# A change to a kernel

A Trainium2 kernel in raw Bass. Each change is traced through the code before it is run; then its result is given, and at the end why.

## The inputs

From the reference program:

~~~python
D_MODEL = 1024
BATCH = 1
SEQ = 256
DEPTH = 2
CTX_LEN = 256
GRID_W = 64
N_MIXERS = 3
NORM_EPS = 1e-6
F32 = jnp.float32
RW_HEAD = 64
RW_HEADS = D_MODEL // RW_HEAD
RW_DECAY_LORA = max(32, int(round(1.8 * D_MODEL ** 0.5 / 32)) * 32)
RW_AAA_LORA = max(32, int(round(1.8 * D_MODEL ** 0.5 / 32)) * 32)
RW_MV_LORA = max(32, int(round(1.3 * D_MODEL ** 0.5 / 32)) * 32)
RW_GATE_LORA = max(32, int(round(0.6 * D_MODEL ** 0.8 / 32)) * 32)
RW_LN_EPS = 64e-5
HY_ORDER = 2
HY_SHORT = 3
HY_EMB = 33
HY_BANDS = (HY_EMB - 1) // 2
HY_FILTER_HIDDEN = 64
HY_INNER_MLPS = 2
HY_FAST_DECAY = 0.3
HY_SLOW_DECAY = 1.5
HY_TARGET = 1e-2
MLA_HEADS = 16
MLA_NOPE = 64
MLA_ROPE = 32
MLA_V = 64
MLA_Q_LORA = 384
MLA_KV_LORA = 256
MLA_SCALE = (MLA_NOPE + MLA_ROPE) ** -0.5
MLA_Q_BLOCK = 128
ROPE_BASE = 10000.0
MOE_GROUPS = 4
MOE_PER_GROUP = 8
MOE_EXPERTS = MOE_GROUPS * MOE_PER_GROUP
MOE_TOPK = 2
MOE_HIDDEN = 512
MOE_ROWS = 256
~~~

The reference program's inputs, by name, type and shape:

~~~text
x: float32 [1, 256, 1024]
c: float32 [1, 1024]
ctx: float32 [1, 256, 1024]
c_ctx: float32 [1024]
ada_w: float32 [2, 1024, 6144]
ada_b: float32 [2, 6144]
norm_g: float32 [2, 2, 1024]
final_g: float32 [1024]
rw_mix: float32 [1, 6, 1024]
rw_wrkv: float32 [1, 3, 1024, 1024]
rw_wo: float32 [1, 1024, 1024]
rw_w0: float32 [1, 2, 1024]
rw_w1: float32 [1, 2, 1024, 64]
rw_w2: float32 [1, 2, 64, 1024]
rw_a0: float32 [1, 2, 1024]
rw_a1: float32 [1, 2, 1024, 64]
rw_a2: float32 [1, 2, 64, 1024]
rw_g1: float32 [1, 1024, 160]
rw_g2: float32 [1, 160, 1024]
rw_kk: float32 [1, 1024]
rw_ka: float32 [1, 1024]
rw_rk: float32 [1, 16, 64]
rw_lnw: float32 [1, 1024]
rw_lnb: float32 [1, 1024]
rw_v0: float32 [0, 1024]
rw_v1: float32 [0, 1024, 32]
rw_v2: float32 [0, 32, 1024]
hy_w_in: float32 [1, 1024, 3072]
hy_b_in: float32 [1, 3072]
hy_conv_w: float32 [1, 3, 3072]
hy_conv_b: float32 [1, 3072]
hy_f_w1: float32 [1, 33, 64]
hy_f_b1: float32 [1, 64]
hy_f_freq: float32 [1, 64]
hy_f_wi: float32 [1, 2, 64, 64]
hy_f_bi: float32 [1, 2, 64]
hy_f_w3: float32 [1, 64, 4096]
hy_skip: float32 [1, 2, 1024]
hy_w_out: float32 [1, 1024, 1024]
hy_b_out: float32 [1, 1024]
mla_w_down: float32 [0, 1024, 672]
mla_q_norm: float32 [0, 384]
mla_kv_norm: float32 [0, 256]
mla_w_uq: float32 [0, 384, 1536]
mla_w_ukv: float32 [0, 256, 2048]
mla_w_o: float32 [0, 1024, 1024]
moe_router: float32 [2, 1024, 36]
moe_router_b: float32 [2, 36]
moe_w_gate: float32 [2, 32, 1024, 512]
moe_w_up: float32 [2, 32, 1024, 512]
moe_w_down: float32 [2, 32, 512, 1024]
~~~

## The kernel

This version passes the check below. Parts that the changes do not touch are left out, as marked.

~~~python
import math
from contextlib import ExitStack
import numpy as np
import concourse.bass as bass
from concourse import mybir
F32 = mybir.dt.float32
I32 = mybir.dt.int32
U32 = mybir.dt.uint32
ALU = mybir.AluOpType
ACT = mybir.ActivationFunctionType
AX = mybir.AxisListType
P = 128
D = 1024
L = 256
KT = D // P
TT = L // P
NORM_EPS = 1e-6
EXPERTS, GROUPS, PER_GROUP, HIDDEN = 32, 4, 8, 512
CAP = 64
HK = HIDDEN // P
EXTRA = 12
MORE = 4
# ... lines 23 to 31 left out
    half, q, k = r % 64, r // 64, np.arange(64)[None, :]
# ... lines 33 to 44 left out
    at, cols = {}, 0
    for name, m in parts.items():
        at[name] = cols
        cols += m.shape[1]
    return at, np.concatenate([np.asarray(m, np.float32) for m in parts.values()], 1)
CONST_AT, CONST_ARRAY = constants()
N_CONST = CONST_ARRAY.shape[1]
class Shared:
    def __init__(self, nc, ctx, arena_cols):
        self.nc, self.ctx = nc, ctx
        self.const = ctx.enter_context(nc.sbuf_tensor("const", [P, N_CONST], F32))
        self.x_res = ctx.enter_context(nc.sbuf_tensor("x_res", [P, TT, D], F32))[:, :, :]
        self.cond = ctx.enter_context(nc.sbuf_tensor("cond", [P, KT], F32))[:, :]
        self.arena = ctx.enter_context(nc.sbuf_tensor("arena", [P, arena_cols], F32))
        self.banks = ctx.enter_context(nc.psum_tensor("banks", [P, 8, 512], F32))
        self.psum = [self.banks[:, b] for b in range(8)]
        self.cols = arena_cols
        self.at = 0
        self.sems = []
    def c(self, name, width=P, rows=P):
        return self.const[0:rows, CONST_AT[name]:CONST_AT[name] + width]
# ... lines 66 to 69 left out
        for _ in range(count):
# ... lines 71 to 75 left out
    def take(self, *shape):
        n = int(np.prod(shape))
        assert self.at + n <= self.cols, (self.at, n, self.cols)
        v = self.arena[:, self.at:self.at + n]
        self.at += n
        names = " ".join(f"a{i}" for i in range(len(shape)))
        if len(shape) > 1:
            v = v.rearrange(f"p ({names}) -> p {names}", **{f"a{i}": s for i, s in enumerate(shape)})
        return v
FIRST = 2 * D
# ... lines 86 to 88 left out
        self.s, self.ins, self.scale, self.shift = s, ins, scale, shift
        self.raw, self.sig, self.cond = s.take(2, KT), s.take(2, KT), s.take(KT, 32)
        self.w = [low[:, t * FIRST:(t + 1) * FIRST] for t in range(6)] + [s.take(FIRST) for _ in range(KT - 6)]
        self.bias, self.row = s.take(512), s.take(512)
# ... lines 93 to 144 left out
class LaterModulation:
    PIECES = 3
    HALF = KT // 2
    def __init__(self, s, ins, mods):
        self.s, self.ins, self.mods = s, ins, mods
        self.cond = s.take(KT, 32)
        self.w = [s.take(512) for _ in range(self.HALF)]
        self.acc, self.bias, self.row = s.take(P), s.take(P), s.take(P)
# ... lines 153 to 168 left out
        piece, half = divmod(k, 2)
# ... lines 170 to 181 left out
        piece, half = divmod(k, 2)
# ... lines 183 to 194 left out
CH = D // P
HALF_DECAY = math.exp(-0.5)
C = 64
STEPS = TOK // C
HALF = STEPS // 2
class RwkvTensors:
    def __init__(self, s):
        s.at = 0
# ... lines 203 to 207 left out
        self.chv = s.take(9, CH)
        self.after = s.at
# ... lines 210 to 214 left out
        self.gate = s.arena[:, self.heads:self.heads + D]
        self.tmp = [s.arena[:, (CH + TT) * D + k * 512:(CH + TT) * D + (k + 1) * 512] for k in range(2)]
        s.at = s.cols - (2 * L + 3 * L + HALF * P + TT * P + 8 + TOK)
# ... lines 218 to 221 left out
        s.at = self.until
# ... lines 223 to 228 left out
        at = slice(n * P, (n + 1) * P)
# ... lines 230 to 237 left out
        at = slice(n * P, (n + 1) * P)
# ... lines 239 to 241 left out
    s.at = r.after
    hT = s.take(KT * 2, L + 2)
# ... lines 244 to 255 left out
    sc, sh, ng, edge = s.take(2, KT), s.take(2, KT), s.take(KT), s.take(KT, 2)
    stat = s.take(4)
    first = FirstModulation(s, ins, s.arena[:, 0:6 * FIRST], sc, sh)
    assert s.at <= r.until
    const_in, ctx_in, x_in, vec_in, rows_in, w_in, a_in, g_in = (s.sem(n) for n in
        ("const_in", "ctx_in", "x_in", "vec_in", "chrow_in", "lora_w_in", "lora_a_in", "lora_g_in"))
    sq_done, var_done, root_done, xn_ready = s.sem("sq_done"), s.sem("var_done"), s.sem("root1"), s.sem("xn_ready")
    turned, raw_act, raw_dve = s.sem("turned"), s.sem("raw_act"), s.sem("raw_dve")
    diff_ready, scale_ready, diff_scaled, tile_ready = s.sem("diff_ready"), s.sem("scale_ready"), s.sem("diff_scaled"), s.sem("tile_ready")
    chv_done, mixed, folded = s.sem("chv_done"), s.sem("mixed"), s.sem("folded")
# ... lines 266 to 273 left out
    def turned_bank(t):
        return s.psum[t if t else 1]
# ... lines 276 to 284 left out
    with nc.Block(name="rwkv_inputs", no_gpsimd_drain=True) as block:
        @block.sync
        def _(sp):
            sp.dma_start(ctxn, ins["ctx"].rearrange("b (i p) d -> p (b i) d", p=P)).then_inc(ctx_in, 16)
            sp.dma_start(s.x_res, ins["x"].rearrange("b (i p) d -> p (b i) d", p=P)).then_inc(x_in, 16)
            first.load_conditions(sp)
            sp.dma_start(s.const[:, :], ins["const"]).then_inc(const_in, 16)
            first.load_weights(sp)
            for z in range(2):
                sp.dma_start(w1[:, :, z], ins["rw_w1"][0, z].rearrange("(p t) r -> p t r", t=KT)).then_inc(w_in, 16)
            for z in range(2):
                sp.dma_start(a1[:, :, z], ins["rw_a1"][0, z].rearrange("(p t) r -> p t r", t=KT)).then_inc(a_in, 16)
            sp.dma_start(g1, ins["rw_g1"][0].rearrange("(p t) r -> p t r", t=KT)).then_inc(g_in, 16)
            r.load_first(sp, ins, 0)
            r.load_values(sp, ins, 0)
# ... lines 300 to 422 left out
        def _(pool):
            pool.wait_ge(w_in, 32)
            pool.wait_ge(vec_in, 2 * 16)
            pool.tensor_tensor(w1m, w1.rearrange("p t a b -> p t (a b)"), mix[:, which["w"]].unsqueeze(2).to_broadcast([P, KT, 2 * RW_LORA]), ALU.mult)
            pool.drain()
            pool.sem_inc(folded, 1)
SLOTS = 3 * STEPS
BLK = HALF * 2
# ... lines 431 to 470 left out
        self.first_bank, self.banks = first_bank, banks
# ... lines 472 to 484 left out
INVERSE = BankUses(inverse_order(), 2, 3, lambda name: name[0] in "zp")
def rwkv_heads(s, r, experts, ins, mods):
    nc = s.nc
    s.at = r.heads
# ... lines 489 to 502 left out
    PR = s.take(2, 2, HALF, 3 * C)
# ... lines 504 to 510 left out
    prod, part = s.take(64), s.take(64)
# ... lines 512 to 531 left out
     yvar, yroot, yn_ready, o_done) = (s.sem(n) for n in names)
# ... lines 533 to 550 left out
        at = j * C if j < HALF else L + (j - HALF) * 2 * C
        return AR[par][z][:, at:at + C]
    def r_of(par, z, j):
        at = L + (j - HALF) * 2 * C + C
        return AR[par][z][:, at:at + C]
    def ar_of(par, z, j):
        at = L + (j - HALF) * 2 * C
# ... lines 558 to 573 left out
    with nc.Block(name="rwkv_heads", no_gpsimd_drain=True) as block:
        @block.sync
        def _(sp):
            wo_rows = ins["rw_wo"][0].rearrange("(m p) n -> p m n", p=P)
            for m in ROUNDS[:-1]:
                n = m + 1
                if 0 <= m < CH:
                    later.load(sp, m, 0, open_done, open_dve)
                for slot in range(SLOTS):
                    if slot == 9 and 0 <= n and n + 1 < CH:
                        sp.wait_ge(open_done, OPEN.done(n, "rg"))
                        r.load_first(sp, ins, n + 1)
                    if slot == 13 and 0 <= n and n + 1 < CH:
                        sp.wait_ge(open_done, OPEN.done(n, "v"))
                        r.load_values(sp, ins, n + 1)
                    if 0 <= m < CH and slot in (3, 8, 12, 15, 19):
                        later.load(sp, m, (3, 8, 12, 15, 19).index(slot) + 1, open_done, open_dve)
                    if m == CH - 2 and slot in (2, 6, 14, 18):
                        h = (2, 6, 14, 18).index(slot)
                        if h == 0:
                            sp.wait_ge(open_done, OPEN.done(CH - 1, "k"))
                        if h == 2:
                            sp.wait_ge(open_done, OPEN.done(CH - 1, "v"))
                        sp.dma_start(r.wo[:, 2 * h:2 * h + 2], wo_rows[:, 2 * h:2 * h + 2]).then_inc(r.wo_in[h], 16)
                    if m == CH - 1 and slot == 2:
                        sp.dma_start(r.x, ins["x"].rearrange("b (i p) d -> p (b i) d", p=P)).then_inc(r.x_in, 16)
                    if m == CH - 1 and slot == 6:
                        sp.wait_ge(later.row_out, 16 * (later.PIECES + 1))
                        sp.dma_start(r.gate, mods[0, 0, 2 * D:3 * D].partition_broadcast(P)).then_inc(r.gate_in, 16)
            later.store(sp, CH - 1, later.PIECES - 1, open_dve)
            sp.wait_ge(y_ready, HALF * CH)
            sp.wait_ge(later.row_out, 16 * later.PIECES * CH)
            experts.load_rows(sp, ins, mods)
            for n in range(FIRST_UNITS[0]):
                experts.load_unit(sp, ins, n, [0, 1])
        @block.gpsimd
        def _(pool):
            def level_masks(n, half):
                pool.wait_ge(mask_ready, 2 * n + half + 1)
                if (n, half) != (0, 0):
                    pool.wait_ge(inv_done, INVERSE.done(*((n, "z2c") if half else (n - 1, "z2l"))))
                src = PR[:, half, :, :, 2 * C:3 * C].rearrange("p h j t -> p (h j) t")
                pool.tensor_tensor(M1, src, mask("lev1", BLK), ALU.mult)
                pool.tensor_tensor(M2, src, mask("lev2", BLK), ALU.mult)
                pool.drain()
                pool.sem_inc(m_ready, 1)
            def faded_state(m, j):
                pool.wait_ge(h_ready, STEPS * m + j + 1)
                pool.tensor_tensor(Hf, H, fade[m % 2][:, :, j:j + 1].to_broadcast([P, 2, C]), ALU.mult).then_inc(hf_ready, 1)
            for m in ROUNDS:
                n = m + 1
                for j in range(STEPS):
                    if 0 <= m < CH and j < STEPS - 1:
                        faded_state(m, j)
                    if 0 <= n < CH and j in (2, STEPS - 1):
                        level_masks(n, j // (STEPS - 1))
            experts.scale_router(pool)
# ... lines 631 to 1446 left out
FIXED, HOT = 4, 4
MOVABLE = EXPERTS - FIXED
WIDE_STEPS = (FIXED + HOT) // 2
# ... lines 1450 to 1456 left out
FIRST_UNITS = (6, 4)
# ... lines 1458 to 1476 left out
class ExpertTensors:
    def __init__(self, s, layer):
# ... lines 1479 to 1484 left out
        at = [b * self.large + k * self.unit for b in blocks for k in range(2)] + [self.tail, self.work]
# ... lines 1486 to 1488 left out
        s.at = 5 * self.large
# ... lines 1490 to 1494 left out
        s.at = self.routing + 5 * MORE * EXPERTS + 2 * TT * MORE * EXPERTS
        self.sc, self.sh, self.ng = s.take(KT), s.take(KT), s.take(KT)
        self.small = s.at
        self.shift_wide = s.arena[:, s.at:s.at + KT * P].rearrange("p (k q) -> p k q", k=KT)
        sem = lambda n: s.nc.alloc_semaphore(name=f"{layer}_{n}")
        self.block_in = [sem(f"block_in{k}") for k in range(SLOTS_OF)]
        self.vec_in, self.router_in, self.gate_in = sem("vec_in"), sem("router_in"), sem("gate_in")
# ... lines 1502 to 1504 left out
    def load_rows(self, sp, ins, mods):
        by_tile = lambda v: v.rearrange("(p t) -> p t", t=KT)
        sp.dma_start(self.sc, by_tile(self.mod_row(mods, 4))).then_inc(self.vec_in, 16)
        sp.dma_start(self.sh, by_tile(self.mod_row(mods, 3))).then_inc(self.vec_in, 16)
        sp.dma_start(self.ng, by_tile(ins["norm_g"][self.layer, 1])).then_inc(self.vec_in, 16)
        sp.dma_start(self.router, ins["moe_router"][self.layer].rearrange("(p t) n -> p t n", t=KT)).then_inc(self.router_in, 16)
        sp.dma_start(self.router_b, ins["moe_router_b"][self.layer].partition_broadcast(P)).then_inc(self.router_in, 16)
# ... lines 1512 to 1528 left out
        src, tiles = {"gate": ("moe_w_gate", KT), "up": ("moe_w_up", KT), "down": ("moe_w_down", HK)}[kind]
        return ins[src].rearrange("l e (p t) n -> l e p (t n)", t=tiles)[self.layer, e]
    def load_unit(self, sp, ins, n, of):
        _, kind, part, cut, slot, _, _ = self.units[n]
        if cut:
            size = self.unit // 4
            for j, e in enumerate(of):
                rows = self.rows(ins, kind, e)[:, part * size:(part + 1) * size]
                sp.dma_start(self.ring[slot][:, j * size:(j + 1) * size], rows).then_inc(self.block_in[slot], 16)
        else:
            sp.dma_start(self.ring[slot], self.rows(ins, kind, of[part])).then_inc(self.block_in[slot], 16)
    def weights(self, n):
        _, kind, _, cut, slot, _, _ = self.units[n]
# ... lines 1542 to 1545 left out
def expert_layer(s, experts, ins, mods, hyena=None, fil=None):
# ... lines 1547 to 1549 left out
    sc, sh, ng = experts.sc, experts.sh, experts.ng
    s.at = experts.large
    hx = s.take(TT, D)
    assert s.at == experts.work
    raw = s.take(KT, TT, P)
    s.at = experts.work + experts.unit
# ... lines 1556 to 1558 left out
    s.at = experts.last
    acc = s.take(TT, D)
    rows_b = s.take(D)
    s.at = experts.routing
# ... lines 1563 to 1566 left out
    prod = s.take(MORE * EXPERTS)
# ... lines 1568 to 1570 left out
    s.at = experts.routing + (2 * KT + 1) * (GROUPS + EXPERTS)
    const_b = s.take(GROUPS + EXPERTS)
    s.at = experts.small
# ... lines 1574 to 1576 left out
    hT = s.take(HK, P)
# ... lines 1578 to 1589 left out
    tmp = s.take(TT, EXPERTS)
# ... lines 1591 to 1609 left out
    vec_in, router_in, gate_in = experts.vec_in, experts.router_in, experts.gate_in
    squares_done, var_done, root_done = s.sem(q + "squares"), s.sem(q + "var"), s.sem(q + "root")
# ... lines 1612 to 1619 left out
    silu_ready, h_ready, hT_done, hT_ready = s.sem(q + "silu"), s.sem(q + "h"), s.sem(q + "hTd"), s.sem(q + "hT")
    y_ready, scat_done = s.sem(q + "y"), s.sem(q + "scat")
# ... lines 1622 to 1624 left out
    with nc.Block(name=f"experts{experts.layer}", no_gpsimd_drain=True) as block:
        @block.sync
        def _(sp):
# ... lines 1628 to 1633 left out
            for n in range(SLOTS_OF, N_UNITS):
                step, used = units[n][0], units[n][6]
                if step >= FIXED // 2 and step != now:
                    now = step
                    first, count = (2 * step - FIXED, 2) if step < WIDE_STEPS else (HOT + 4 * (step - WIDE_STEPS), 4)
# ... lines 1639 to 1800 left out
        def turned_rows(eng, tiles, i):
            eng.wait_ge(gath_done, i + 1)
            for k in tiles:
                src = (X0, X1)[k // 4][:, k % 4 * P:(k % 4 + 1) * P]
# ... lines 1805 to 1818 left out
        def _(act):
# ... lines 1820 to 1835 left out
            for t in range(TT):
                act.activation(glog[:, t, 4:8], glog[:, t, 0:4], ACT.Exp, bias=small[:, t, 3:4],
                               accum_out=small[:, t, 4:5])
# ... lines 1839 to 1875 left out
        def select_step(dve, i):
            if i < FIXED // 2:
                slots, weights, first, count = slot_of, weight_of, 2 * i, 2
            elif i < WIDE_STEPS:
                slots, weights, first, count = moved_slot, moved_weight, 2 * i - FIXED, 2
            else:
                slots, weights, first, count = moved_slot, moved_weight, HOT + 4 * (i - WIDE_STEPS), 4
# ... lines 1883 to 1891 left out
        def _(dve):
# ... lines 1893 to 1967 left out
            def rank_experts():
                mine, theirs = (key.unsqueeze(k).to_broadcast([P, MOVABLE, MOVABLE]) for k in (2, 1))
                back = iota[:, 1:MOVABLE + 1]
# ... lines 1971 to 2065 left out
        def _(pool):
            for k in range(4):
                c = slice(k % 2 * 512, (k % 2 + 1) * 512)
                pool.wait_ge(gated, k + 1)
                pool.tensor_tensor(s.x_res[:, k // 2, c], s.x_res[:, k // 2, c], acc[:, k // 2, c], ALU.add)
            pool.drain()
            pool.sem_inc(added, 1)
# ... lines 2073 to 2099 left out
class HyenaTensors:
    SLOTS = 2
    def __init__(self, s, experts):
        self.ring = s.arena[:, experts.large * 2:experts.large * 3].rearrange("p (b t n) -> p b t n", b=2, t=KT)
        s.at = experts.unit
        first = s.take(2, 2, D)
        s.at = experts.work
        second = s.take(2, D)
        self.even, self.both = s.take(2, 256), s.take(2, TT, 256)
# ... lines 2109 to 2111 left out
        s.at = experts.tail
        self.khat = [[first[:, 0], first[:, 1]], [s.take(2, D), second]]
# ... lines 2114 to 2116 left out
        self.fwd = [self.hc[:, o + n * 512:o + (n + 1) * 512].rearrange("p (i f) -> p i f", i=2) for n in range(2)]
# ... lines 2118 to 2120 left out
        self.sc, self.sh, self.ng = s.take(KT), s.take(KT), s.take(KT)
        self.skip, self.norm = s.take(16), s.take(16)
        self.rows, self.rows2 = s.take(P), s.take(P)
        self.f_w3, self.window = self.khat[1]
        sem = lambda n: s.nc.alloc_semaphore(name="hy_" + n)
        self.hc_in, self.w_in, self.vec_in, self.rows_in = sem("hc_in"), sem("w_in"), sem("vec_in"), sem("rows_in")
        self.ring_in = [sem(f"ring_in{k}") for k in range(self.SLOTS)]
    def load_ring(self, sp, ins, b):
        src = ins["hy_w_in"][0].rearrange("(p t) n -> p t n", t=KT)
        sp.dma_start(self.ring[:, b % self.SLOTS], src[:, :, b * 512:(b + 1) * 512]).then_inc(self.ring_in[b % self.SLOTS], 16)
    def load_small(self, sp, ins, mods):
        sp.dma_start(self.sc, mods[1, 0, D:2 * D].rearrange("(p t) -> p t", t=KT)).then_inc(self.vec_in, 16)
        sp.dma_start(self.sh, mods[1, 0, 0:D].rearrange("(p t) -> p t", t=KT)).then_inc(self.vec_in, 16)
        sp.dma_start(self.ng, ins["norm_g"][1, 0].rearrange("(p t) -> p t", t=KT)).then_inc(self.vec_in, 16)
# ... lines 2135 to 2139 left out
SINES = 3
class HyenaFilter:
# ... lines 2142 to 2148 left out
        self.banks = s.psum[2:4]
        self.pair = s.banks[:, 2:4]
    @staticmethod
    def unit(k):
        od, q = divmod(k - SINES, 4)
# ... lines 2154 to 2158 left out
    def load(self, act, ins):
# ... lines 2160 to 2167 left out
        for od in range(2):
            act.dma_start(hy.f_w3[od * FH:(od + 1) * FH], ins["hy_f_w3"][0, :, od * 2 * D:(od + 1) * 2 * D].rearrange("r (a n) -> r a n", a=2)).then_inc(self.f3_in, 16)
        act.dma_start(hy.window[:, 1], ins["hy_deltas"].partition_broadcast(P)).then_inc(self.delta_in, 16)
    def multiply(self, pe, k):
# ... lines 2172 to 2183 left out
        else:
            q, od = self.unit(k)
# ... lines 2186 to 2201 left out
    def activate(self, act, ins, k):
        hy = self.hy
        if k < SINES:
            act.wait_ge(self.arg_done, k + 1)
            rows_of = slice(0, P if k == 2 else FH)
            act.activation(hy.hd[rows_of, :], hy.arg[rows_of, :], ACT.Sin).then_inc(self.hd_ready, 1)
        else:
            q, od = self.unit(k)
            u = k - SINES
            if k == SINES:
                act.wait_ge(self.delta_in, 16)
                for i in range(TT):
                    act.activation(hy.window[:, i], hy.window[:, 1], ACT.Exp, scale=hy.minus_t[:, i:i + 1]).then_inc(self.win_ready, 1)
            act.wait_ge(self.spec_done, u + 1)
            act.activation(hy.even, self.pair[:, :, 0:256], ACT.Copy).then_inc(self.even_ready, 1)
            act.activation(hy.both, hy.both, ACT.Abs).then_inc(self.mag_ready, 1)
    def combine(self, dve, k):
        hy = self.hy
        if k < SINES:
            dve.wait_ge(self.f_done, k + 1)
            at = slice(0, P if k == 2 else FH)
# ... lines 2223 to 2235 left out
        q, od = self.unit(k)
        u, c = k - SINES, slice(q * 256, (q + 1) * 256)
# ... lines 2238 to 2244 left out
        dve.tensor_tensor(hy.both[:, 0], h0, h1, ALU.add)
        dve.tensor_tensor(hy.both[:, 1], h0, h1, ALU.subtract)
        dve.drain()
        dve.sem_inc(self.taps_ready, 1)
        dve.wait_ge(self.even_ready, u + 1)
        for part in range(2):
            a, b = hy.even[:, part], self.pair[:, part, 256:512]
            dve.tensor_tensor(hy.khat[od][part][:, 0, c], a, b, ALU.add)
            first, second = ((a, b), (b, a))[part]
            dve.tensor_tensor(hy.khat[od][part][:, 1, c], first, second, ALU.subtract)
        dve.wait_ge(self.mag_ready, u + 1)
        dve.tensor_tensor(hy.both[:, 0], hy.both[:, 0], hy.both[:, 1], ALU.max)
        dve.drain()
        dve.sem_inc(self.abs_ready, 1)
        dve.wait_ge(self.abs_done, u + 1)
        m = od * CH + 2 * q
# ... lines 2261 to 2266 stand in the diff
    SLOTS = hy.SLOTS
    win_ring = [hy.ring[:, k] for k in range(SLOTS)]
    fwd, khat = hy.fwd, hy.khat
    sc, sh, ng, skip, norm = hy.sc, hy.sh, hy.ng, hy.skip, hy.norm
    rows, rows2 = hy.rows, hy.rows2
    s.at = experts.large
    tmp = s.take(2, D)
    s.at = experts.work + 2 * D
# ... lines 2275 to 2281 stand in the diff
    assert s.at <= 2 * experts.large
    s.at = 3 * experts.large
    u = s.take(BLK, L)
    hT = s.take(KT, L)
    big = s.take(2, 2, 2, D)
    assert s.at == 5 * experts.large
    vt = s.take(TT, D)
    halves = s.take(2 * D)
    assert s.at <= experts.tail
    vhat, prod = big[:, 0], big[:, 1]
    gate, b_out = tmp[:, 0], tmp[:, 1]
    w_out = hy.ring.rearrange("p b t n -> p (b t n)").rearrange("p (m n) -> p m n", m=CH)
    half_a, half_b = (halves[:, k * D:(k + 1) * D].rearrange("p (f n) -> p f n", f=2) for k in range(2))
    S = lambda n: s.sem("hy_" + n)
    vec_in, rows_in, ring_in = hy.vec_in, hy.rows_in, hy.ring_in
    inv_in = S("inv_in")
    def by_parity(v):
        return v.rearrange("p (j i) -> p i j", i=2)
    def split(v):
        return v.rearrange("p (i j) -> p i j", i=2)
    chv_done, chv_read = S("chv_done"), S("chv_read")
    sq_done, var_done, root_done, xn_ready, xnT_done, hT_ready, scale_ready = (S(n) for n in
        ("sq", "var", "root", "xn", "xnT", "hT", "scale"))
    in_done, up_ready, u_ready = S("in_done"), S("up_ready"), S("u_ready")
# ... lines 2306 to 2320 stand in the diff
                b, q = divmod(n, 4)
                k, l = b % SLOTS, b // SLOTS
                if q == 0:
                    pe.wait_ge(ring_in[k], l * 16 + 16)
                pe.wait_ge(up_ready, n + 1)
                for t in range(KT):
# ... lines 2327 to 2332 stand in the diff
            s.keep_warm(pe, s.psum[0], 4)
            pe.wait_ge(xn_ready, TT)
            for t in range(KT):
                if t == KT - 1:
                    pe.wait_ge(chv_read, 1)
                for i in range(TT):
                    mm = pe.transpose(s.psum[t][:, i * P:(i + 1) * P], vt[:, i, t::KT], s.c("ident"))
                mm.then_inc(xnT_done, 1)
# ... lines 2341 to 2456 stand in the diff
                if m == 0:
                    pe.wait_ge(wout_in[0], 16)
                for k in range(4):
                    out_product(m, k)
            pe.wait_ge(wout_in[1], 16)
            for k in range(4):
                for m in range(CH // 2, CH):
                    if k == 0:
                        pe.wait_ge(y_ready, 9 + m)
                    mm = out_product(m, k)
                mm.then_inc(o_done, 1)
            experts.const_row(pe, s.psum[0])
        @block.gpsimd
        def _(pool):
# ... lines 2471 to 2527 stand in the diff
                    dve.drain()
                    dve.tensor_tensor(part, part, gate[:, c], ALU.mult)
                    dve.drain()
                    dve.tensor_tensor(s.x_res[:, i, c], s.x_res[:, i, c], part, ALU.add)
def final_norm(s, ins, out):
    nc = s.nc
    s.at = 0
    g = s.take(D)
    junk = s.take(D)
    y = s.take(TT, D)
    stat = s.take(2)
    g_in, sq_done, var_done, root_done, y_ready, y_out = (s.sem("fin_" + n) for n in ("g", "sq", "var", "root", "y", "out"))
    with nc.Block(name="final_norm", no_gpsimd_drain=True) as block:
        @block.sync
        def _(sp):
            sp.dma_start(g, ins["final_g"].partition_broadcast(P)).then_inc(g_in, 16)
            dst = out[0].rearrange("(i p) d -> i p d", p=P)
            for i in range(TT):
                sp.wait_ge(y_ready, i + 1)
                sp.dma_start(dst[i], y[:, i]).then_inc(y_out, 16)
            sp.wait_ge(y_out, 16 * TT)
        @block.scalar
        def _(act):
            for i in range(TT):
                act.activation(junk, s.x_res[:, i], ACT.Square, accum_out=stat[:, i:i + 1])
                act.drain()
            act.sem_inc(sq_done, 1)
            act.wait_ge(var_done, 1)
            act.activation(stat, stat, ACT.Sqrt).then_inc(root_done, 1)
        @block.vector
        def _(dve):
            dve.wait_ge(sq_done, 1)
            dve.tensor_scalar(stat, stat, 1.0 / D, NORM_EPS, ALU.mult, ALU.add).then_inc(var_done, 1)
            dve.wait_ge(root_done, 1)
            dve.reciprocal(stat, stat)
            dve.wait_ge(g_in, 16)
            dve.drain()
            for i in range(TT):
                dve.scalar_tensor_tensor(y[:, i], s.x_res[:, i], stat[:, i:i + 1], g, ALU.mult, ALU.mult).then_inc(y_ready, 1)
USED = ["x", "c", "ctx", "c_ctx", "ada_w", "ada_b", "norm_g", "final_g",
# ... lines 2568 to 2570 left out
        "hy_f_w3", "hy_skip", "hy_w_out", "hy_b_out",
        "moe_router", "moe_router_b", "moe_w_gate", "moe_w_up", "moe_w_down"]
ARENA = 49672
def build(nc, ins, out):
    mods = nc.dram_tensor("mods", (2, 2, 6 * D), F32, kind="Internal").ap()
    with ExitStack() as ctx:
        s = Shared(nc, ctx, ARENA)
        r = RwkvTensors(s)
        experts = [ExpertTensors(s, layer) for layer in range(2)]
        hyena = HyenaTensors(s, experts[0])
        rwkv_inputs(s, r, ins)
        rwkv_heads(s, r, experts[0], ins, mods)
        s.clear_semaphores()
        expert_layer(s, experts[0], ins, mods, hyena, HyenaFilter(s, hyena))
# ... lines 2585 to 2593 left out
    ins = {n[3:]: nc.dram_tensor(n, a.shape, F32, kind="ExternalInput").ap() for n, a in arrays.items()}
# ... lines 2595 to 2598 left out
~~~

## The check

Each version is built for the chip and then run in the instruction-level simulator with its race detector on. The run must end, and the outputs must be finite and agree with the reference within bounds. A version can fail by a data race, a semaphore race, a deadlock, NaN or inf, wrong values, a read of memory that it has not written, or a refusal by the build. The simulator fills memory that was never written with NaN and refuses most reads of bytes that still belong to an earlier tile. The race detector takes semaphore waits and drains, with what follows from them, as order. Queue order serves between TensorE's matmuls and transposes, except in the row-tile case below; on another engine it does not order a compute instruction's write after an earlier compute instruction's read, whatever the distance. It also counts as data races, when nothing orders them, two engines on one PSUM bank and 32-partition quadrant, reads included; two matmuls from different row tiles of one tiling mode into one bank and quadrant; and two Pool instructions in which different Q7 cores both read or both write the same 16 partitions, the cores being counted from each operand's start partition. A wait on an engine's compute instruction covers its earlier compute instructions. Most reads of SBUF or PSUM bytes last written under another tensor's name are refused, padding included.

## Change 1, to the kernel above

~~~diff
--- before.py
+++ after.py
@@ -2261,6 +2261,7 @@
         dve.reciprocal(hy.norm[:, m:m + 2], self.banks[0][:, 0:4:2]).then_inc(self.read, 1)
         dve.drain()
         dve.tensor_scalar(hy.norm[:, m:m + 2], hy.norm[:, m:m + 2], 1.0 / FREQ, None, ALU.mult)
+UPS = 4
 def hyena_layer(s, hy, experts, ins, mods):
     nc = s.nc
     BLK = HY_BLK
@@ -2275,7 +2276,7 @@
     inverse = s.take(2, 2, 256)
     inv = [inverse[:, n] for n in range(2)]
     s.at = experts.work + experts.unit
-    up = [s.take(L + 2) for _ in range(2)]
+    up = [s.take(L + 2) for _ in range(UPS)]
     chv = s.take(P)
     stat = s.take(2)
     pos = s.take(L)
@@ -2306,15 +2307,34 @@
     vT_done, vt_ready, dft_done, vhat_ready, real_ready, imag_ready, y_done, y_ready = (S(n) for n in
         ("vT_done", "vt_ready", "dft_done", "vhat_ready", "real_ready", "imag_ready", "y_done", "y_ready"))
     wout_in, row_in = [S(f"wout_in{h}") for h in range(2)], S("row_in")
-    TAPS = (3, 4, 5, 6)
-    with nc.Block(name="hyena_inputs", no_gpsimd_drain=True) as block:
+    o_done, skip_ready, half_ready = S("o_done"), S("skip_ready"), S("half_ready")
+    half_even = [half_b[:, part] for part in range(2)]
+    part_of = lambda half: slice(half * 512, (half + 1) * 512)
+    def turned_bank(half, i):
+        return s.psum[(4, 5, 2, 3)[half * 2 + i]]
+    def y_bank(od, m):
+        return s.psum[((2, 3, 2, 3), (0, 1, 2, 3))[od][m // 2]]
+    with nc.Block(name="hyena", no_gpsimd_drain=True) as block:
         @block.sync
         def _(sp):
             sp.dma_start(inverse, ins["hy_const"][:, HY_EARLY:].rearrange("p (n i f) -> p n i f", n=2, i=2)).then_inc(inv_in, 16)
             for b in range(SLOTS, BLK // 4):
                 sp.wait_ge(in_done, 4 * (b - SLOTS) + 4)
                 hy.load_ring(sp, ins, b)
-            experts.load_unit(sp, ins, 0, [0, 1])
+                if b == SLOTS + 1:
+                    experts.load_unit(sp, ins, 0, [0, 1])
+            sp.wait_ge(imag_ready, 2)
+            experts.load_unit(sp, ins, 1, [0, 1])
+            src = ins["hy_w_out"][0].rearrange("(m p) n -> p m n", p=P)
+            for h in range(2):
+                sp.wait_ge(in_done, BLK - 4 + 4 * h)
+                sp.dma_start(w_out[:, 4 * h:4 * h + 4], src[:, 4 * h:4 * h + 4]).then_inc(wout_in[h], 16)
+            sp.dma_start(gate, mods[1, 0, 2 * D:3 * D].partition_broadcast(P)).then_inc(row_in, 16)
+            sp.dma_start(b_out, ins["hy_b_out"][0].partition_broadcast(P)).then_inc(row_in, 16)
+            sp.wait_ge(y_done, 8)
+            experts.load_rows(sp, ins, mods)
+            for n in range(2, FIRST_UNITS[1]):
+                experts.load_unit(sp, ins, n, [0, 1])
         @block.tensor
         def _(pe):
             def in_block(n):
@@ -2327,6 +2347,47 @@
                     mm = pe.matmul(s.psum[n % 2][:, 0:L], win_ring[k][:, t, q * P:(q + 1) * P], hT[:, t],
                                    start=(t == 0), stop=(t == KT - 1))
                 mm.then_inc(in_done, 1)
+            def turn_values(od, half):
+                if od:
+                    pe.wait_ge(y_ready, 4 * half + 4)
+                    pe.wait_ge(vhat_ready, 4)
+                elif half == 0:
+                    pe.wait_ge(u_ready, 2 + CH)
+                for i in range(TT):
+                    for m in range(4 * half, 4 * half + 4):
+                        mm = pe.transpose(turned_bank(half, i)[:, m % 4 * P:(m % 4 + 1) * P], u[:, m, i * P:(i + 1) * P], s.c("ident"))
+                    mm.then_inc(vT_done, 1)
+            def transform(od, half):
+                pe.wait_ge(vt_ready, od * 4 + 2 * half + 2)
+                for part in range(2):
+                    if od or half:
+                        pe.wait_ge(vhat_ready, (od * 2 + half - 1) * 2 + part + 1)
+                    for i in range(TT):
+                        pe.matmul(s.psum[4 + part * 2 + i][:, :], fwd[part][:, i, 0:P],
+                                  vt[:, i, part_of(half)], start=True, stop=True).then_inc(dft_done, 1)
+            def back(od, half):
+                if od == 0 and half == 0:
+                    pe.wait_ge(inv_in, 16)
+                    pe.wait_ge(vt_ready, 4)
+                if od == 0 and half == 1:
+                    pe.wait_ge(y_ready, 4)
+                if od == 1 and half == 0:
+                    pe.wait_ge(up_ready, 2 + BLK)
+                    pe.wait_ge(y_ready, 8)
+                if od == 1:
+                    pe.wait_ge(vt_ready, 8)
+                for part in range(2):
+                    pe.wait_ge((real_ready, imag_ready)[part], od * 2 + half + 1)
+                    for m in range(4 * half, 4 * half + 4):
+                        for ft in range(2):
+                            mm = pe.matmul(y_bank(od, m)[:, m % 2 * L:(m % 2 + 1) * L], prod[:, part, ft, m * P:(m + 1) * P], inv[part][:, ft],
+                                           start=(m % 2 == 0 and part == 0 and ft == 0), stop=(m % 2 == 1 and part == 1 and ft == 1))
+                        if part == 1 and m % 2:
+                            mm.then_inc(y_done, 1)
+            def out_product(m, k):
+                i, h = divmod(k, 2)
+                return pe.matmul(s.psum[4 + k][:, :], u[:, CH + m, i * P:(i + 1) * P], w_out[:, m, h * 512:(h + 1) * 512],
+                                 start=(m == 0), stop=(m == CH - 1))
             pe.wait_ge(rows_in, 96)
             pe.transpose(s.psum[7][:, 0:5 * BLK], rows[0:5 * BLK, :], s.c("ident")[0:5 * BLK, 0:5 * BLK])
             pe.transpose(s.psum[7][:, 128:144], rows2[0:16, :], s.c("ident")[0:16, 0:16]).then_inc(chv_done, 1)
@@ -2341,116 +2402,25 @@
             pe.wait_ge(hT_ready, KT)
             for n in range(BLK):
                 in_block(n)
-            pe.wait_ge(u_ready, 2 + CH)
+                if n == 9:
+                    turn_values(0, 0)
+                    turn_values(0, 1)
+                if n == 10:
+                    transform(0, 0)
+                if n == 13:
+                    transform(0, 1)
+                if n == 15:
+                    back(0, 0)
+                if n == 18:
+                    back(0, 1)
+                if n == 21:
+                    turn_values(1, 0)
+                if n == 22:
+                    transform(1, 0)
+            turn_values(1, 1)
+            transform(1, 1)
             for half in range(2):
-                for i in range(TT):
-                    for m in range(4 * half, 4 * half + 4):
-                        mm = pe.transpose(s.psum[TAPS[half * 2 + i]][:, m % 4 * P:(m % 4 + 1) * P], u[:, m, i * P:(i + 1) * P], s.c("ident"))
-                    mm.then_inc(vT_done, 1)
-        @block.scalar
-        def _(act):
-            def biased(n, q):
-                act.wait_ge(in_done, n + 1)
-                act.wait_ge(u_ready, n + 1)
-                act.activation(up[q][:, 1:L + 1], s.psum[q][:, 0:L], ACT.Identity, bias=chv[:, n:n + 1]).then_inc(up_ready, 1)
-            for i in range(TT):
-                act.activation(tmp[:, 0], s.x_res[:, i], ACT.Square, accum_out=stat[:, i:i + 1])
-                act.drain()
-            act.sem_inc(sq_done, 1)
-            act.wait_ge(var_done, 1)
-            act.activation(stat, stat, ACT.Sqrt).then_inc(root_done, 1)
-            act.wait_ge(scale_ready, 1)
-            for t in range(KT):
-                act.wait_ge(xnT_done, t + 1)
-                act.activation(hT[:, t], s.psum[t][:, 0:L], ACT.Identity, bias=sh[:, t:t + 1], scale=sc[:, t:t + 1]).then_inc(hT_ready, 1)
-            act.sem_inc(up_ready, 2)
-            for n in range(BLK):
-                biased(n, n % 2)
-            for half in range(2):
-                for i in range(TT):
-                    act.wait_ge(vT_done, half * 2 + i + 1)
-                    act.activation(vt[:, i, half * 512:(half + 1) * 512], s.psum[TAPS[half * 2 + i]][:, :], ACT.Copy).then_inc(vt_ready, 1)
-        @block.vector
-        def _(dve):
-            def convolve(n, q):
-                dve.wait_ge(up_ready, n + 3)
-                at = lambda k: chv[:, n + k * BLK:n + k * BLK + 1]
-                dve.tensor_scalar(pos, up[q][:, 0:L], at(2), at(1), ALU.mult, ALU.add)
-                dve.drain()
-                dve.scalar_tensor_tensor(pos, up[q][:, 1:L + 1], at(3), pos, ALU.mult, ALU.add)
-                dve.drain()
-                dve.scalar_tensor_tensor(split(u[:, n]), by_parity(up[q][:, 2:L + 2]), at(4), by_parity(pos), ALU.mult, ALU.add)
-                dve.drain()
-                dve.sem_inc(u_ready, 1)
-            dve.wait_ge(chv_done, 1)
-            dve.tensor_copy(chv[:, 0:5 * BLK], s.psum[7][:, 0:5 * BLK])
-            dve.tensor_copy(skip, s.psum[7][:, 128:144]).then_inc(chv_read, 1)
-            for k in range(2):
-                dve.memset(up[k][:, 0:1], 0.0)
-                dve.memset(up[k][:, L + 1:L + 2], 0.0)
-            dve.drain()
-            dve.sem_inc(u_ready, 2)
-            dve.wait_ge(sq_done, 1)
-            dve.tensor_scalar(stat, stat, 1.0 / D, NORM_EPS, ALU.mult, ALU.add).then_inc(var_done, 1)
-            dve.wait_ge(root_done, 1)
-            dve.reciprocal(stat, stat)
-            dve.drain()
-            for i in range(TT):
-                dve.tensor_scalar(vt[:, i], s.x_res[:, i], stat[:, i:i + 1], None, ALU.mult).then_inc(xn_ready, 1)
-            dve.wait_ge(vec_in, 48)
-            dve.tensor_scalar(sc, sc, 1.0, None, ALU.add)
-            dve.drain()
-            dve.tensor_tensor(sc, sc, ng, ALU.mult).then_inc(scale_ready, 1)
-            for n in range(BLK):
-                convolve(n, n % 2)
-    o_done, skip_ready, half_ready = S("o_done"), S("skip_ready"), S("half_ready")
-    half_even = [half_b[:, part] for part in range(2)]
-    with nc.Block(name="hyena_convolutions", no_gpsimd_drain=True) as block:
-        @block.sync
-        def _(sp):
-            src = ins["hy_w_out"][0].rearrange("(m p) n -> p m n", p=P)
-            for h in range(2):
-                sp.dma_start(w_out[:, 4 * h:4 * h + 4], src[:, 4 * h:4 * h + 4]).then_inc(wout_in[h], 16)
-            sp.dma_start(gate, mods[1, 0, 2 * D:3 * D].partition_broadcast(P)).then_inc(row_in, 16)
-            sp.dma_start(b_out, ins["hy_b_out"][0].partition_broadcast(P)).then_inc(row_in, 16)
-            sp.wait_ge(imag_ready, 2)
-            experts.load_unit(sp, ins, 1, [0, 1])
-            sp.wait_ge(y_done, 8)
-            experts.load_rows(sp, ins, mods)
-            for n in range(2, FIRST_UNITS[1]):
-                experts.load_unit(sp, ins, n, [0, 1])
-        @block.tensor
-        def _(pe):
-            for od in range(2):
-                for half in range(2):
-                    if od:
-                        pe.wait_ge(y_ready, 4 * half + 4)
-                    for i in range(TT if od else 0):
-                        for m in range(4 * half, 4 * half + 4):
-                            mm = pe.transpose(s.psum[half * 2 + i][:, m % 4 * P:(m % 4 + 1) * P], u[:, m, i * P:(i + 1) * P], s.c("ident"))
-                        mm.then_inc(vT_done, 1)
-                    pe.wait_ge(vt_ready, od * 4 + 2 * half + 2)
-                    for part in range(2):
-                        if od or half:
-                            pe.wait_ge(vhat_ready, (od * 2 + half - 1) * 2 + part + 1)
-                        for i in range(TT):
-                            pe.matmul(s.psum[4 + part * 2 + i][:, :], fwd[part][:, i, 0:P],
-                                      vt[:, i, half * 512:(half + 1) * 512], start=True, stop=True).then_inc(dft_done, 1)
-                if od == 0:
-                    pe.wait_ge(inv_in, 16)
-                for half in range(2):
-                    for part in range(2):
-                        pe.wait_ge((real_ready, imag_ready)[part], od * 2 + half + 1)
-                        for m in range(4 * half, 4 * half + 4):
-                            for ft in range(2):
-                                mm = pe.matmul(s.psum[m // 2][:, m % 2 * L:(m % 2 + 1) * L], prod[:, part, ft, m * P:(m + 1) * P], inv[part][:, ft],
-                                               start=(m % 2 == 0 and part == 0 and ft == 0), stop=(m % 2 == 1 and part == 1 and ft == 1))
-                            if part == 1 and m % 2:
-                                mm.then_inc(y_done, 1)
-            def out_product(m, k):
-                i, h = divmod(k, 2)
-                return pe.matmul(s.psum[4 + k][:, :], u[:, CH + m, i * P:(i + 1) * P], w_out[:, m, h * 512:(h + 1) * 512],
-                                 start=(m == 0), stop=(m == CH - 1))
+                back(1, half)
             pe.wait_ge(vhat_ready, 8)
             for m in range(CH // 2):
                 pe.wait_ge(y_ready, 9 + m)
@@ -2471,57 +2441,150 @@
             experts.scale_router(pool)
         @block.scalar
         def _(act):
-            for od in range(2):
-                for half in range(2):
-                    c = slice(half * 512, (half + 1) * 512)
-                    for i in range(TT if od else 0):
-                        act.wait_ge(vT_done, od * 4 + half * 2 + i + 1)
-                        act.activation(vt[:, i, c], s.psum[half * 2 + i][:, :], ACT.Copy).then_inc(vt_ready, 1)
-                    for part in range(2):
-                        act.wait_ge(dft_done, (od * 2 + half) * 4 + part * 2 + 1)
-                        if od or half:
-                            act.wait_ge(imag_ready, od * 2 + half)
-                        act.activation(half_even[part], s.psum[4 + part * 2][:, :], ACT.Copy).then_inc(half_ready, 1)
-                for m in range(CH):
+            def biased(n):
+                act.wait_ge(in_done, n + 1)
+                act.wait_ge(u_ready, max(2, n - 1))
+                act.activation(up[n % UPS][:, 1:L + 1], s.psum[n % 2][:, 0:L], ACT.Identity, bias=chv[:, n:n + 1]).then_inc(up_ready, 1)
+            def copy_values(od, half):
+                for i in range(TT):
+                    act.wait_ge(vT_done, od * 4 + half * 2 + i + 1)
+                    if od:
+                        act.wait_ge(dft_done, 8)
+                    act.activation(vt[:, i, part_of(half)], turned_bank(half, i)[:, :], ACT.Copy).then_inc(vt_ready, 1)
+            def even_parts(od, half):
+                for part in range(2):
+                    act.wait_ge(dft_done, (od * 2 + half) * 4 + part * 2 + 1)
+                    if od or half:
+                        act.wait_ge(vhat_ready, (od * 2 + half) * 2)
+                    act.activation(half_even[part], s.psum[4 + part * 2][:, :], ACT.Copy).then_inc(half_ready, 1)
+            def scaled_values(od, ms):
+                for m in ms:
                     act.activation(u[:, m], u[:, m], ACT.Copy, scale=skip[:, od * CH + m:od * CH + m + 1]).then_inc(skip_ready, 1)
+            for i in range(TT):
+                act.activation(tmp[:, 0], s.x_res[:, i], ACT.Square, accum_out=stat[:, i:i + 1])
+                act.drain()
+            act.sem_inc(sq_done, 1)
+            act.wait_ge(var_done, 1)
+            act.activation(stat, stat, ACT.Sqrt).then_inc(root_done, 1)
+            act.wait_ge(scale_ready, 1)
+            for t in range(KT):
+                act.wait_ge(xnT_done, t + 1)
+                act.activation(hT[:, t], s.psum[t][:, 0:L], ACT.Identity, bias=sh[:, t:t + 1], scale=sc[:, t:t + 1]).then_inc(hT_ready, 1)
+            act.sem_inc(up_ready, 2)
+            for n in range(BLK):
+                biased(n)
+                if n == 9:
+                    copy_values(0, 0)
+                    copy_values(0, 1)
+                if n == 11:
+                    even_parts(0, 0)
+                if n == 12:
+                    scaled_values(0, range(4))
+                if n == 13:
+                    scaled_values(0, range(4, CH))
+                if n == 14:
+                    even_parts(0, 1)
+                if n == 21:
+                    copy_values(1, 0)
+                if n == 23:
+                    even_parts(1, 0)
+            copy_values(1, 1)
+            even_parts(1, 1)
+            scaled_values(1, range(CH))
         @block.vector
         def _(dve):
-            for od in range(2):
-                for half in range(2):
-                    c = slice(half * 512, (half + 1) * 512)
-                    for part in range(2):
-                        dve.wait_ge(half_ready, (od * 2 + half) * 2 + part + 1)
-                        dve.wait_ge(dft_done, (od * 2 + half) * 4 + part * 2 + 2)
-                        a, b = half_even[part], s.psum[5 + part * 2][:, :]
-                        dve.tensor_tensor(vhat[:, part, 0, c], a, b, ALU.add)
-                        first, second = ((a, b), (b, a))[part]
-                        dve.tensor_tensor(vhat[:, part, 1, c], first, second, ALU.subtract).then_inc(vhat_ready, 1)
-                    dve.drain()
-                    dve.tensor_tensor(prod[:, 0, :, c], vhat[:, 0, :, c], khat[od][0][:, :, c], ALU.mult)
-                    dve.tensor_tensor(half_a, vhat[:, 1, :, c], khat[od][1][:, :, c], ALU.mult)
-                    dve.drain()
-                    dve.tensor_tensor(prod[:, 0, :, c], prod[:, 0, :, c], half_a, ALU.subtract).then_inc(real_ready, 1)
-                    dve.tensor_tensor(prod[:, 1, :, c], vhat[:, 0, :, c], khat[od][1][:, :, c], ALU.mult)
-                    dve.drain()
-                    dve.tensor_tensor(half_a, vhat[:, 1, :, c], khat[od][0][:, :, c], ALU.mult)
-                    dve.drain()
-                    dve.tensor_tensor(prod[:, 1, :, c], prod[:, 1, :, c], half_a, ALU.add).then_inc(imag_ready, 1)
-                    dve.drain()
-                for m in range(CH):
+            def convolve(n):
+                dve.wait_ge(up_ready, n + 3)
+                at, raw = lambda k: chv[:, n + k * BLK:n + k * BLK + 1], up[n % UPS]
+                dve.tensor_scalar(pos, raw[:, 0:L], at(2), at(1), ALU.mult, ALU.add)
+                dve.drain()
+                dve.scalar_tensor_tensor(pos, raw[:, 1:L + 1], at(3), pos, ALU.mult, ALU.add)
+                dve.drain()
+                dve.scalar_tensor_tensor(split(u[:, n]), by_parity(raw[:, 2:L + 2]), at(4), by_parity(pos), ALU.mult, ALU.add)
+                dve.drain()
+                dve.sem_inc(u_ready, 1)
+            def spectrum(od, half):
+                c = part_of(half)
+                for part in range(2):
+                    dve.wait_ge(half_ready, (od * 2 + half) * 2 + part + 1)
+                    dve.wait_ge(dft_done, (od * 2 + half) * 4 + part * 2 + 2)
+                    a, b = half_even[part], s.psum[5 + part * 2][:, :]
+                    dve.tensor_tensor(vhat[:, part, 0, c], a, b, ALU.add)
+                    first, second = ((a, b), (b, a))[part]
+                    dve.tensor_tensor(vhat[:, part, 1, c], first, second, ALU.subtract).then_inc(vhat_ready, 1)
+                dve.drain()
+            def real_part(od, half):
+                c = part_of(half)
+                dve.tensor_tensor(prod[:, 0, :, c], vhat[:, 0, :, c], khat[od][0][:, :, c], ALU.mult)
+                dve.tensor_tensor(half_a, vhat[:, 1, :, c], khat[od][1][:, :, c], ALU.mult)
+                dve.drain()
+                dve.tensor_tensor(prod[:, 0, :, c], prod[:, 0, :, c], half_a, ALU.subtract).then_inc(real_ready, 1)
+            def imaginary_part(od, half):
+                c = part_of(half)
+                dve.tensor_tensor(prod[:, 1, :, c], vhat[:, 0, :, c], khat[od][1][:, :, c], ALU.mult)
+                dve.drain()
+                dve.tensor_tensor(half_a, vhat[:, 1, :, c], khat[od][0][:, :, c], ALU.mult)
+                dve.drain()
+                dve.tensor_tensor(prod[:, 1, :, c], prod[:, 1, :, c], half_a, ALU.add).then_inc(imag_ready, 1)
+                dve.drain()
+            def gated_values(od, ms):
+                for m in ms:
                     dve.wait_ge(y_done, od * 4 + m // 2 + 1)
                     dve.wait_ge(skip_ready, od * CH + m + 1)
-                    dve.scalar_tensor_tensor(u[:, m], s.psum[m // 2][:, m % 2 * L:(m % 2 + 1) * L], norm[:, od * CH + m:od * CH + m + 1], u[:, m], ALU.mult, ALU.add)
+                    dve.scalar_tensor_tensor(u[:, m], y_bank(od, m)[:, m % 2 * L:(m % 2 + 1) * L], norm[:, od * CH + m:od * CH + m + 1], u[:, m], ALU.mult, ALU.add)
                     dve.drain()
                     if od == 0:
                         dve.tensor_tensor(u[:, m], u[:, m], u[:, CH + m], ALU.mult).then_inc(y_ready, 1)
                     else:
                         dve.tensor_tensor(by_parity(u[:, CH + m]), split(u[:, m]), split(u[:, 2 * CH + m]), ALU.mult).then_inc(y_ready, 1)
+            dve.wait_ge(chv_done, 1)
+            dve.tensor_copy(chv[:, 0:5 * BLK], s.psum[7][:, 0:5 * BLK])
+            dve.tensor_copy(skip, s.psum[7][:, 128:144]).then_inc(chv_read, 1)
+            for v in up:
+                dve.memset(v[:, 0:1], 0.0)
+                dve.memset(v[:, L + 1:L + 2], 0.0)
+            dve.drain()
+            dve.sem_inc(u_ready, 2)
+            dve.wait_ge(sq_done, 1)
+            dve.tensor_scalar(stat, stat, 1.0 / D, NORM_EPS, ALU.mult, ALU.add).then_inc(var_done, 1)
+            dve.wait_ge(root_done, 1)
+            dve.reciprocal(stat, stat)
+            dve.drain()
+            for i in range(TT):
+                dve.tensor_scalar(vt[:, i], s.x_res[:, i], stat[:, i:i + 1], None, ALU.mult).then_inc(xn_ready, 1)
+            dve.wait_ge(vec_in, 48)
+            dve.tensor_scalar(sc, sc, 1.0, None, ALU.add)
+            dve.drain()
+            dve.tensor_tensor(sc, sc, ng, ALU.mult).then_inc(scale_ready, 1)
+            for n in range(BLK):
+                convolve(n)
+                if n == 11:
+                    spectrum(0, 0)
+                if n == 12:
+                    real_part(0, 0)
+                if n == 13:
+                    imaginary_part(0, 0)
+                if n == 14:
+                    spectrum(0, 1)
+                if n == 15:
+                    real_part(0, 1)
+                if n == 16:
+                    imaginary_part(0, 1)
+                if n in (17, 18):
+                    gated_values(0, range(2 * n - 34, 2 * n - 32))
+                if n in (20, 21):
+                    gated_values(0, range(2 * n - 36, 2 * n - 34))
+            for half in range(2):
+                spectrum(1, half)
+                real_part(1, half)
+                imaginary_part(1, half)
+            gated_values(1, range(CH))
             dve.wait_ge(row_in, 32)
             out = u[:, 2 * CH:3 * CH].rearrange("p a b -> p (a b)")
             for i in range(TT):
                 for h in range(2):
                     k = i * 2 + h
-                    c = slice(h * 512, (h + 1) * 512)
+                    c = part_of(h)
                     part = out[:, k * 512:(k + 1) * 512]
                     dve.wait_ge(o_done, k + 1)
                     dve.tensor_tensor(part, s.psum[4 + k][:, :], b_out[:, c], ALU.add)
~~~

### Trace

1. Hunks in order.
   - `UPS = 4`; `up` becomes four rows of L+2.
   - `TAPS` goes, and the two Blocks become one. `turned_bank` gives banks 4,5,2,3. `y_bank` gives 2,3,2,3 for od 0 and 0,1,2,3 for od 1.
   - SP: unit 0 moves to b == 3. Unit 1, `w_out`, gate and bias, router rows and later units follow behind waits on `imag_ready`, `in_done` and `y_done`.
   - PE: `turn_values`, `transform` and `back` are interleaved with `in_block(n)`.
   - ACT: `biased` uses `up[n % UPS]` and waits on `u_ready` at `max(2, n - 1)`. Copies, even parts and scaling are interleaved.
   - DVE: `convolve`, `spectrum`, `real_part`, `imaginary_part` and `gated_values` are interleaved.

2. Space. If `unit` is KT*512 = 4096 and `large` is 8192, as `hx` and the ring view suggest, `work + unit` = 2D + 8192 + 4096 = 14336. The takes are 4*258 + 128 + 2 + 256 = 1418 columns, ending at 15754. The limit is 16384, so 630 columns (2520 bytes) remain and the assert holds. Both edge columns of all four rows are set by `for v in up:`, and the drain and `sem_inc(u_ready, 2)` publish them.

3. Is an `up` row overwritten too early? `biased(4)` writes up[0] after `u_ready` 3, which is 2 plus convolve(0). `biased(13)` needs 12, so convolve(9) is done, the last reader of up[1]. `biased(23)` needs 22, so convolve(19) is done. Each `sem_inc` follows a drain. `convolve(n)` waits `up_ready` n+3, so biased(n) is complete. `at, raw = lambda k: ..., up[n % UPS]` parses as a pair, since the comma ends the lambda.

4. Banks 0 and 1. `in_block(n)` waits `up_ready` n+1, which is 2 plus biased 0..n-2, so bank n%2 has been read. `back(1, 0)` takes banks 0 and 1 after `up_ready` 26, when biased(23) is done.

5. First turn, at PE n=9. `u_ready` 10 means convolve(0..7) is done. Banks 4,5,2,3 were read by ACT's hT copies, covered by `hT_ready` 8. ACT copies into `vt` after `xnT_done` 8 was seen earlier, so the transposes of the normalized x are finished with it. Could `scaled_values(0, ...)` at n=12 and n=13 overwrite u[0..7] under a transpose? `vT_done` 4 was awaited in `copy_values(0, 1)`, so no.

6. transform(0,0), at n=10. `vt_ready` 2 frees banks 4 and 5; bank 7's channel values were read before `chv_read`. Then transform(0,1), at n=13: part 0 waits `vhat_ready` 1, part 1 waits 2. Each vhat increment follows DVE's read of bank 5 or 7, and DVE had waited `half_ready`, which follows ACT's read of 4 or 6. No two engines meet in one bank.

7. `half_even` reuse now waits `vhat_ready` instead of `imag_ready`. (0,1) waits 2, (1,0) waits 4, (1,1) waits 6: exactly the spectra that read the old copies. `half_a` is a separate D columns, used in `real_part` and `imaginary_part` only by DVE. In `real_part` its last read precedes the drain inside `imaginary_part`, and that one's final drain precedes the next `real_part`.

8. Banks 2 and 3 hold turned values, then y twice, then turned values again, then y.
   - back(0,0), n=15: `vt_ready` 4 says ACT has read them.
   - back(0,1), n=18: `y_ready` 4 says DVE has gated m=0..3.
   - turn_values(1,1): `y_ready` 8.
   - back(1,1): behind `vt_ready` 8.

   Within a bank, the start flag falls on even m, part 0, ft 0. The odd m then finds cleared bits and overwrites, and part 1 accumulates. That is the single-`first_mm` idiom with disjoint columns that the Trainium skill's PSUM page allows. The two groups using bank 2 for od 0 are sequential, not open together.

9. Banks 4 and 5 in the second order. turn_values(1,0), n=21, waits `y_ready` 4 and `vhat_ready` 4, so dft(0,1) has been read. `copy_values(1, 0)` overwrites vt's first half after `dft_done` 8. transform(1,0) needs `vt_ready` 6 and `vhat_ready` 3, 4. transform(1,1) needs `vt_ready` 8 and `vhat_ready` 5, 6. Output products wait `vhat_ready` 8.

10. `prod` reuse. real_part(1,0) writes columns that back(0,0) read. DVE saw `y_done` 2 at n=18 and 4 at n=21, before the loop ended. `vhat` is reread and rewritten only on DVE across drains.

11. Gated values. n=17 gives m 0,1; n=18 gives 2,3; n=20 gives 4,5; n=21 gives 6,7. u[8..15] come from convolve(8..15), all drained. `skip_ready` m+1 orders ACT's in-place scaling first. For od 1, `skip_ready` 9+m follows `vT_done` 8, and u[16..23] are complete.

12. Can the queues lock?
    - PE n=13 needs DVE's spectrum at n=11. That needs ACT's even parts at n=11, which need PE n=10 and in_block(11).
    - PE n=15 needs `imag_ready` 1 from DVE n=13, hence biased(13) and in_block(13), both earlier.
    - PE n=18 needs `y_ready` 4 from DVE after convolve(18), whose input in_block(18) precedes back(0,1). It also needs back(0,0) and DVE's (0,1) spectrum. ACT serves that at n=14 after in_block(14), and transform(0,1) was at PE n=13.
    - PE n=21 needs `y_ready` 4. PE n=22 needs ACT's copy after biased(21), fed by in_block(21).
    - The end: turn_values(1,1) needs `y_ready` 8 from DVE n=21, fed by back(0,1). transform(1,1) needs spectrum(1,0), after convolve(23) and ACT n=23.

    Every edge points backwards.

13. SP. Ring loads wait `in_done` 4, 8, 12, 16. `imag_ready` 2 frees khat[0], read last in imaginary_part(0,1). `w_out` halves cover ring slots 0 and 1 in turn; `in_done` 20 releases b=4 and 24 releases b=5. Gate and bias land in `tmp`, whose only earlier use here is ACT's Square, ordered by `sq_done` and what follows. Router rows wait `y_done` 8, after the last reads of `vt` and `halves`.

14. Unit 0 now starts at `in_done` 8 instead of 16. Its slot table is left out. By the printed offsets every 4096-column slot but the one at column 0 has a hyena tensor in it, and that stretch has none. The old placement also overlapped live `khat`, `inverse`, `u` and `hT`, so only such a free slot fits it. No conflict can be shown from the printed lines.

15. Counters. `u_ready`, `y_ready` and `vhat_ready` are raised by DVE alone, `dft_done` and `y_done` by PE alone, `vt_ready` by ACT alone. The two-DMA `row_in` is awaited at its full 32. Operands stay legal: one PSUM input per DVE instruction, fp32 writes, nothing from Pool in PSUM.

16. Weighing. No fault survived. The riskiest new access is back(0,1) rewriting banks 2 and 3 while DVE gates the first half, closed by `pe.wait_ge(y_ready, 4)`. The remaining doubt is the hidden slot of unit 0. The forecast is that the version should pass.

Verdict before the run: it passes the check (chance of passing: 88 in 100).

### Result

The version passed the check. It also gave the right result on a Trainium2 chip.

## Why change 1 passed

A near version failed with a data race:

~~~text
PsumBankConflict: PSUM bank conflict (core 0): Activation READ(banks) and the earlier PE WRITE(banks) both use PSUM bank 0, partitions 0-31, and nothing orders them: the earlier instruction is PE instruction #6192 and engine Activation is only synchronized with PE instructions through #6184.
Prior Instruction I-13502 :  PE Matmult out=[dt.float32@banks_set+256:[[4096, 128], [1, 256]]] in=[dt.float32@arena_set+32512:[[49672, 128], [1, 256]], dt.float32@arena_set+20096:[[49672, 128], [1, 128]]] start_tensor_calc=False stop_tensor_calc=True tile_size=(128, 128) tile_position=(0, 0)  update:S[hy_in_done]++1
[cut]
~~~

From that version to this one:

~~~diff
--- before.py
+++ after.py
@@ -2308,5 +2308,4 @@
         ("vT_done", "vt_ready", "dft_done", "vhat_ready", "real_ready", "imag_ready", "y_done", "y_ready"))
     wout_in, row_in = [S(f"wout_in{h}") for h in range(2)], S("row_in")
-    TAPS = (3, 4, 5, 6)
     o_done, skip_ready, half_ready = S("o_done"), S("skip_ready"), S("half_ready")
     half_even = [half_b[:, part] for part in range(2)]
@@ -2315,5 +2314,5 @@
         return s.psum[(4, 5, 2, 3)[half * 2 + i]]
     def y_bank(od, m):
-        return s.psum[((1, 2, 3, 1), (0, 1, 2, 3))[od][m // 2]]
+        return s.psum[((2, 3, 2, 3), (0, 1, 2, 3))[od][m // 2]]
     with nc.Block(name="hyena", no_gpsimd_drain=True) as block:
         @block.sync
@@ -2346,5 +2345,5 @@
                 pe.wait_ge(up_ready, n + 1)
                 for t in range(KT):
-                    mm = pe.matmul(s.psum[0][:, n % 2 * L:(n % 2 + 1) * L], win_ring[k][:, t, q * P:(q + 1) * P], hT[:, t],
+                    mm = pe.matmul(s.psum[n % 2][:, 0:L], win_ring[k][:, t, q * P:(q + 1) * P], hT[:, t],
                                    start=(t == 0), stop=(t == KT - 1))
                 mm.then_inc(in_done, 1)
@@ -2372,5 +2371,5 @@
                     pe.wait_ge(vt_ready, 4)
                 if od == 0 and half == 1:
-                    pe.wait_ge(y_ready, 2)
+                    pe.wait_ge(y_ready, 4)
                 if od == 1 and half == 0:
                     pe.wait_ge(up_ready, 2 + BLK)
@@ -2446,5 +2445,5 @@
                 act.wait_ge(in_done, n + 1)
                 act.wait_ge(u_ready, max(2, n - 1))
-                act.activation(up[n % UPS][:, 1:L + 1], s.psum[0][:, n % 2 * L:(n % 2 + 1) * L], ACT.Identity, bias=chv[:, n:n + 1]).then_inc(up_ready, 1)
+                act.activation(up[n % UPS][:, 1:L + 1], s.psum[n % 2][:, 0:L], ACT.Identity, bias=chv[:, n:n + 1]).then_inc(up_ready, 1)
             def copy_values(od, half):
                 for i in range(TT):
~~~

The tightest place is the input projection, where PE fills one PSUM bank while ACT empties another. The passing version writes `s.psum[n % 2][:, 0:L]`. PE's `pe.wait_ge(up_ready, n + 1)` means biased(0) to biased(n-2) are done, so the last reader of that bank has finished, while biased(n-1) may still be reading the other bank.

The near version used `s.psum[0][:, n % 2 * L:(n % 2 + 1) * L]` under the same wait. The columns were disjoint but the bank was shared. Its message shows this: a PE write at `banks_set+256`, an odd block, in bank 0. ACT was synchronized only through #6184, eight matmuls before #6192, which fits one block of KT = 8. The reader is likely biased of the preceding even block.

Moving odd blocks to bank 1 takes that bank from the first-order results, so `y_bank` uses banks 2 and 3 twice. That makes `pe.wait_ge(y_ready, 4)` necessary: back(0, 1) starts only after DVE has read m = 0 to 3.

The deciding rule is the Trainium skill's PSUM page, and the check's: two engines must be ordered per bank and quadrant, disjoint columns included.

The trace in hindsight. The forecast was right. Step 4 decided it: `up_ready` n+1 covers biased 0 to n-2, so bank n%2 has been read before the next write. Step 8 closed the consequence for banks 2 and 3 with `y_ready` 4.

Step 2 assumed the values of `unit` and `large`. Step 14 rested on left-out lines, inferring unit 0's slot at column 0, and step 13 did not see unit 1's slot. The pass settles that these loads met no conflict that the check reports; it does not confirm the inferred slot.

To carry over. When projections, transforms and their readers are interleaved in one block, check each PE write against the other engine's unfinished read by PSUM bank and quadrant, not by column, and then recheck the waits of every result moved to another bank.
